# A change to a kernel

A Trainium2 kernel in raw Bass. Each change is traced through the code before it is run; then its result is given, and at the end why.

## The inputs

From the reference program:

~~~python
D_MODEL = 1024
BATCH = 1
SEQ = 512
DEPTH = 1
N_HEADS = 8
HEAD_DIM = 64
V_DIM = 2 * HEAD_DIM
QK_WIDTH = N_HEADS * 2 * HEAD_DIM
ATTN_WIDTH = N_HEADS * V_DIM
Q_BLOCK = 128
SSM_WIDTH = D_MODEL // 2
SSM_GROUP = 16
SSM_GROUPS = SSM_WIDTH // SSM_GROUP
SSM_STATE = 64
DT_MIN = 1e-3
DT_MAX = 1e-1
D_FF = 4 * D_MODEL
N_BUCKETS = 32
MAX_DISTANCE = 128
EPS = 1e-6
IN_WIDTH = 2 * QK_WIDTH + ATTN_WIDTH + SSM_WIDTH + 2 * D_MODEL
SPLITS = [QK_WIDTH, 2 * QK_WIDTH, 2 * QK_WIDTH + ATTN_WIDTH,
          2 * QK_WIDTH + ATTN_WIDTH + SSM_WIDTH,
          2 * QK_WIDTH + ATTN_WIDTH + SSM_WIDTH + D_MODEL]
kernel_name = 'hybrid_diffattn_s5_gated_block'
~~~

The reference program's inputs, by name, type and shape:

~~~text
x: float32 [1, 512, 1024]
g_mix: float32 [1, 1024]
w_in: float32 [1, 1024, 5632]
lambda_q1: float32 [1, 64]
lambda_k1: float32 [1, 64]
lambda_q2: float32 [1, 64]
lambda_k2: float32 [1, 64]
subln_g: float32 [1, 128]
rel_bias: float32 [32, 8]
ssm_a_re: float32 [1, 32, 64]
ssm_a_im: float32 [1, 32, 64]
ssm_log_dt: float32 [1, 32]
ssm_b_re: float32 [1, 32, 64, 16]
ssm_b_im: float32 [1, 32, 64, 16]
ssm_c_re: float32 [1, 32, 16, 64]
ssm_c_im: float32 [1, 32, 16, 64]
ssm_d: float32 [1, 512]
w_glu: float32 [1, 512, 2048]
w_out: float32 [1, 1024, 1024]
g_mlp: float32 [1, 1024]
w1: float32 [1, 1024, 4096]
w2: float32 [1, 4096, 1024]
g_final: float32 [1024]
~~~

## The kernel

This version passes the check below. Parts that the changes do not touch are left out, as marked.

~~~python
import math
from contextlib import ExitStack
import numpy as np
import concourse.bass as bass
from concourse import mybir
from concourse.alu_op_type import AluOpType as ALU
ACT = mybir.ActivationFunctionType
F32 = mybir.dt.float32
F32R = mybir.dt.float32r
P = 128
SEQ, D_MODEL = 512, 1024
N_HEADS, HEAD_DIM, V_DIM = 8, 64, 128
SSM_WIDTH, SSM_GROUP, SSM_GROUPS, SSM_STATE = 512, 16, 32, 64
D_FF = 4096
N_BUCKETS, MAX_DISTANCE = 32, 128
EPS = 1e-6
LAM_INIT = 0.8 - 0.6 * math.exp(-0.3 * 0)
MASKED = -1e30
TOK = SEQ // P
KT = D_MODEL // P
UT = SSM_WIDTH // P
PAIRS = SSM_GROUPS // 2
CHUNK = 8
CHUNKS = SEQ // CHUNK
TAPS = 2 * CHUNK - 1
BIAS_W = 640
FIRST_LO = 512
SKEW = 32
BLOCKS = N_HEADS * TOK
RING = 4
U_SSM, U_V, U_GA, U_QK, U_GS, U_GLU, U_OUT, U_MLP = 0, 4, 12, 20, 36, 44, 52, 60
U_BT, U_TAPS, U_DRIVE = 10, 13, 15
CHUNKS_FF, UPS, TILES = 4, 8, 4
PRODUCTS = 7
STEPS = UPS + 2 * PRODUCTS
N_UNITS = U_MLP + STEPS * CHUNKS_FF
A11, A12, A22, S1, S2, S3, S4 = range(7)
ORDER = (A11, A12, S2, S1, S3, S4, A22)
PLUS = 10
LAST_FF = CHUNKS_FF - 1
COL_Q, COL_K, COL_V, COL_U, COL_GA, COL_GS = 0, 1024, 2048, 3072, 3584, 4608
B_SCORE, B_WT, B_O, B_QK, B_GATE, B_Y, B_S, B_T = 0, 2, 3, 4, 5, 7, 4, 4
def bucket_onehot():
    rel = SEQ - 1 - np.arange(BIAS_W)
    n = np.maximum(rel, 0)
    exact = N_BUCKETS // 2
    large = exact + (np.log(np.maximum(n, 1).astype(np.float32) / np.float32(exact)).astype(np.float32)
                     / np.float32(math.log(MAX_DISTANCE / exact)) * np.float32(N_BUCKETS - exact)).astype(np.int32)
    bucket = np.where(n < exact, n, np.minimum(large, N_BUCKETS - 1))
    return ((bucket[None, :] == np.arange(N_BUCKETS)[:, None]) & (rel >= 0)[None, :]).astype(np.float32)
def build(nc, x, g_mix, w_in, lambda_q1, lambda_k1, lambda_q2, lambda_k2, subln_g, rel_bias,
# ... lines 52 to 56 left out
    def sb(name, shape, dt=F32, offset=None):
        size = 4 * int(np.prod(shape[1:]))
        if offset is None:
            offset = at["next"]
            at["next"] += (size + 31) // 32 * 32
        at[name] = offset
        return nc.alloc_sbuf_tensor_at(name, list(shape), dt, offset=offset)
    def sem(name):
        return ctx.enter_context(nc.semaphore(name))
# ... lines 66 to 72 left out
    V = sb("V", [P, TOK, D_MODEL])
    u_sb = sb("u_sb", [P, TOK, SSM_WIDTH])
    u_nat = sb("u_nat", [P, CHUNK, PAIRS, SSM_GROUP])
    BT = sb("BT", [P, PAIRS, 2, P])
    UTc = sb("UTc", [P, PAIRS, P])
    CL = sb("CL", [P, 2, PAIRS, CHUNK + 1, SSM_GROUP])
    S = sb("S", [P, 2, PAIRS, CHUNKS])
# ... lines 80 to 123 left out
    BL = sb("BL", [P, PAIRS, 2, CHUNK, SSM_GROUP], offset=at["mixA"])
# ... lines 125 to 162 left out
    ps = ctx.enter_context(nc.psum_tensor("ps", [P, 8, 512], F32))
    g1_col, g2_col, d_col = cols[:, 0:KT], cols[:, KT:2 * KT], cols[:, 2 * KT:2 * KT + UT]
    u_dram = nc.dram_tensor("u_dram", [SEQ, SSM_WIDTH], F32, kind="Internal").ap()
    y_dram = nc.dram_tensor("y_dram", [SEQ, SSM_WIDTH], F32, kind="Internal").ap()
    taps_dram = nc.dram_tensor("taps_dram", [SSM_WIDTH, TAPS * SSM_GROUP], F32, kind="Internal").ap()
    frow_dram = nc.dram_tensor("frow_dram", [N_HEADS, SKEW, BIAS_W], F32, kind="Internal").ap()
# ... lines 169 to 198 left out
    gT_hi_done = sem("gT_hi_done"); gT_lo_done = sem("gT_lo_done")
    qk_copied = sem("qk_copied"); qk_lo_done = sem("qk_lo_done")
    score_ready = sem("score_ready"); first_map = sem("first_map"); score_read = sem("score_read"); nmax_ready = sem("nmax_ready")
    exp_done = sem("exp_done"); att_step = sem("att_step"); wT_ready = sem("wT_ready")
# ... lines 203 to 208 left out
    def col_unit(w, c0):
        return w[:, c0:c0 + P].rearrange("(k p) n -> p k n", p=P)
    def row_unit(w, r0, c0):
        return w[r0:r0 + 2 * P, c0:c0 + 512].rearrange("(k p) n -> p k n", p=P)
# ... lines 213 to 228 left out
    NATS = 3 * 12
    def up_source(c, n):
        c0 = 1024 * c + P * n
        return w1[:, c0:c0 + P].rearrange("(k p) n -> p k n", p=P)
    def down_source(c, m):
        x, y = ((0, 0), (0, 1), (1, 1), (1, 0))[m // 2]
        r0 = 1024 * c + 512 * (m % 2)
        rows = w2[r0:r0 + 512, 512 * y:512 * y + 512].rearrange("(k x p) n -> x p k n", x=2, p=P)
        return rows[x]
    def raw_slot(m):
        return raw[:, m, :] if m < RING else raw2[:, m - RING, :]
    def raw_pair(m):
        return raw[:, 2 * m:2 * m + 2, :] if m < 2 else raw2[:, 2 * m - 4:2 * m - 2, :]
    B11, B12, B22, B21 = (raw_pair(m) for m in range(4))
    def raw_landed(eng, c, m, down):
        if m < RING:
            eng.wait_ge(raw_in[m], 16 * (U_MLP // RING + 2 * c + down + 1))
        else:
            eng.wait_ge(raw2_in[m - RING], 16 * (2 * c + down + 1))
    def up_unit(c, n):
        return U_MLP + STEPS * c + n
    def turn_of(c, j):
        return 7 - j if c == LAST_FF and j in (3, 4) else j
    def product_unit(c, j, i):
        return U_MLP + STEPS * c + UPS + 2 * turn_of(c, j) + i
    def product_raw(j, i):
        return (raw_slot(i), raw_slot(6 + i), raw_slot(i), T1_w[:, i, :], raw_slot(2 + i), raw_slot(4 + i),
                raw_slot(6 + i))[j]
    def up_bank(c, n):
        return (6, 7, 0, 1, 6, 7, 6, 7)[n] if c == 0 else 6 + n % 2
    def product_bank(c, j, t):
        if c == LAST_FF and j >= 5:
            return 2 * (j - 5) + t
        return (0, 6, 2, 6, 4, 6, 6)[j] + t
    def product_done(eng, c, j, t):
        if t == 0:
            eng.wait_ge(nat_ready, NATS + PRODUCTS * c + turn_of(c, j) + 1)
        else:
            eng.wait_ge(unit_used, product_unit(c, j, 1) + 1)
    def last_unit(c):
        if c < 2:
            return U_V + 4 * c + 3
        if c < 4:
            return U_GA + 4 * (c - 2) + 3
        if c < 6:
            return U_GS + 4 * (c - 4) + 3
        if c < 10:
            return U_GLU + 2 * (c - 6) + 1
        return U_OUT + 4 * (c - 10) + 3
    def qk_bank(v):
        if v == 1:
            return B_SCORE
        return (B_QK, B_GATE)[v % 2]
    HI_HI, LO_HI, HI_LO = range(3)
    SCORE_ORDER = ((2, 0, 0), (2, 1, 0), (2, 0, 1), (2, 1, 1), (2, 0, 2), (2, 1, 2),
# ... lines 284 to 286 left out
    def score_place(n, m):
        i = n % TOK
        bank, c0 = ((B_SCORE + m, 0), (5, 256 * m), (B_SCORE + m, P), (6 + m, 0))[i]
        return ps[:, bank, c0:c0 + P * (i + 1)]
    def paired(n):
        return n < TOK * (N_HEADS - 1)
    def turned_bank(n):
        return B_QK if paired(n) and n % TOK == TOK - 1 else B_WT
    def scores_needed(n):
        return TOK * (n // TOK) + (1, 4, 4, 4)[n % TOK]
    def gate_bank(c, t):
        return (B_QK, B_GATE)[t % 2] if c == 4 else t
    def ut_bank(n):
        return (6, 7, 4, 5)[n]
    def turn_y_bank(k):
        return (5, 6, 7, 4)[k]
    def turn_bank(g, k):
        if g == 2 and k >= 4:
            return k - 4
        return (B_T + k) % 8 if g == 0 else B_T + k % 4
    def wait_rows(eng, c, t):
        if t < TOK - 1:
            eng.wait_ge(nat_ready, (TOK - 1) * c + t + 1)
        else:
            eng.wait_ge(unit_used, last_unit(c) + 1)
# ... lines 312 to 315 left out
        def load_raw(u):
            if u >= RING:
                sp.wait_ge(w_lo_done, u - RING + 1)
            if u == RING:
                sp.wait_ge(first_lo, 1)
            dst = raw[:, u % RING, :]
            src = unit_source(u)
            sp.dma_start(dst.rearrange("p (k n) -> p k n", k=src.shape[1]), src).then_inc(raw_in[u % RING], 16)
        def load_bias(h):
            if h >= 2:
                sp.wait_ge(score_read, 2 * TOK * (h - 1))
            else:
                sp.wait_ge(taps_mm, 1)
                sp.wait_ge(frow_done, 16)
            for p0 in range(0, P, SKEW):
                src = bass.AP(frow_dram.tensor, h * SKEW * BIAS_W + P - 1 - p0, [[BIAS_W - 1, SKEW], [1, SEQ]])
                sp.dma_start(bias[p0:p0 + SKEW, h % 2, :], src).then_inc(bias_in[h % 2], 16)
# ... lines 333 to 351 left out
        def load_u():
            sp.wait_ge(u_stored, 16)
            for g2 in range(2):
                src = bass.AP(u_dram.tensor, 256 * g2, [[CHUNK * SSM_WIDTH, CHUNKS], [SSM_WIDTH, CHUNK], [1, 256]])
                dst = u_nat[64 * g2:64 * g2 + 64, :, :, :].rearrange("p t i h -> p t (i h)")
                sp.dma_start(dst, src).then_inc(u_loaded, 16)
        def store_taps():
            sp.wait_ge(taps_set, 2 * UT)
            sp.dma_start(taps_dram.rearrange("(b p) n -> p b n", p=P), taps[:, :, :]).then_inc(taps_stored, 16)
        def load_toep():
            sp.wait_ge(drive_mm, 2)
            sp.wait_ge(taps_stored, 16)
            row = TAPS * SSM_GROUP
            for t in range(CHUNK):
                src = bass.AP(taps_dram.tensor, SSM_GROUP * (CHUNK - 1 - t),
                              [[row, SSM_GROUP], [SSM_GROUP * row, SSM_GROUPS], [1, P]])
                sp.dma_start(toep[SSM_GROUP * t:SSM_GROUP * t + SSM_GROUP, :, :], src).then_inc(toep_in, 16)
        def cross_cl():
            sp.wait_ge(CL_done, 2)
            sp.dma_start(CLx[64:128, 0, :, :], CL[0:64, 1, :, 1:CHUNK + 1, :].rearrange("p i t h -> p i (t h)")).then_inc(CL_crossed, 16)
            sp.dma_start(CLx[0:64, 1, :, :], CL[64:128, 0, :, 1:CHUNK + 1, :].rearrange("p i t h -> p i (t h)")).then_inc(CL_crossed, 16)
        def turn_states():
            sp.wait_ge(states_done, 2)
            for g2 in range(2):
                for ri in range(2):
                    sp.dma_start(Sx[64 * ri:64 * ri + 64, g2, :, :], S[64 * g2:64 * g2 + 64, ri, :, :]).then_inc(S_turned, 16)
        def move_y():
            sp.wait_ge(y_copied, UT)
            for g2 in range(2):
                dst = bass.AP(y_dram.tensor, 256 * g2, [[CHUNK * SSM_WIDTH, CHUNKS], [SSM_WIDTH, CHUNK], [1, 256]])
                src = y_sb[64 * g2:64 * g2 + 64, :, :, :].rearrange("p t i h -> p t (i h)")
                sp.dma_start(dst, src).then_inc(y_stored, 16)
        def load_y():
            sp.wait_ge(y_stored, 32)
            sp.dma_start(y_nat[:, :, :], y_dram.rearrange("(t p) n -> p t n", p=P)).then_inc(y_loaded, 16)
# ... lines 387 to 412 left out
        def load_block(m, src):
            landed = raw_in[m] if m < RING else raw2_in[m - RING]
            sp.dma_start(raw_slot(m).rearrange("p (k n) -> p k n", k=src.shape[1]), src).then_inc(landed, 16)
# ... lines 416 to 440 left out
    N_PRM, N_CONST, N_COLS = 3, 13, 3
    def last_half(t):
        return 1 if t < 2 else 0
    def qk_lo(which, h):
        return first_qk_lo[:, which, :] if h == 0 else (q_lo, k_lo)[which][:, h % 2, :]
    def half_cols(t, which):
        h = last_half(t) if which else 1 - last_half(t)
        return slice(512 * h, 512 * h + 512)
    def gain_rows(eng, mult, t, done):
        eng.wait_ge(plus_done, PLUS * LAST_FF + 7 + t)
        mult(xg[:, t, :], x2[:, t, half_cols(t, 1)], gfin[:, half_cols(t, 1)], ALU.mult).then_inc(done, 1)
# ... lines 452 to 494 left out
        def gain_first(t):
            pool.wait_ge(x_sq, 2 * TOK + t + 2)
            nc.gpsimd.tensor_tensor(x2[:, t, half_cols(t, 0)], x2[:, t, half_cols(t, 0)], gfin[:, half_cols(t, 0)],
                                    ALU.mult).then_inc(gained, 1)
# ... lines 499 to 508 left out
    def _(act):
        def col(src):
            return src.rearrange("(k p) -> k p", p=P)
# ... lines 512 to 526 left out
        def split_hi(u):
            if u >= N_UNITS:
                return
            act.wait_ge(raw_in[u % RING], 16 * (u // RING + 1))
            if u >= RING:
                act.wait_ge(unit_used, u - RING + 1)
            nc.scalar.activation(w_hi[:, u % RING, :], raw[:, u % RING, :], ACT.Identity).then_inc(w_hi_done, 1)
        def turn_hi(g, k, gain):
            act.wait_ge(turned, KT * g + k + 1)
            kw = {} if gain is None else {"scale": gain[:, k:k + 1]}
            nc.scalar.activation(hT_hi[:, k, :], ps[:, turn_bank(g, k), :], ACT.Identity, **kw).then_inc(hT_hi_done, 1)
# ... lines 538 to 567 left out
        def copy_c():
            for ri in range(2):
                act.wait_ge(c_turned, ri + 1)
                for g2 in range(2):
                    rows = slice(64 * g2, 64 * g2 + 64)
                    src = ps[rows, 4 + ri, :].rearrange("p (t j g h) -> p (t j) g h", t=UT, g=2, h=SSM_GROUP)
                    nc.scalar.activation(c_pk[rows, ri, :, :], src[:, :, g2, :], ACT.Identity).then_inc(c_packed, 1)
        def copy_ut():
            for n in range(UT):
                act.wait_ge(ut_turned, n + 1)
                nc.scalar.activation(UTc[:, 4 * n:4 * n + 4, :].rearrange("p i c -> p (i c)"),
                                     ps[:, ut_bank(n), :], ACT.Identity).then_inc(ut_copied, 1)
        def keep_cl():
            act.wait_ge(CL_done, 2)
            for g2 in range(2):
                rows = slice(64 * g2, 64 * g2 + 64)
                nc.scalar.activation(CLx[rows, g2, :, :], CL[rows, g2, :, 1:CHUNK + 1, :].rearrange("p i t h -> p i (t h)"),
                                     ACT.Identity).then_inc(CL_kept, 1)
        def copy_bt(ri):
            for n in range(UT):
                act.wait_ge(bt_turned, UT * ri + n + 1)
                nc.scalar.activation(BT[:, 4 * n:4 * n + 4, ri, :],
                                     ps[:, B_S + n, :].rearrange("p (i s) -> p i s", i=4),
                                     ACT.Identity).then_inc(bt_copied, 1)
# ... lines 592 to 617 left out
        def copy_qk(v):
            act.wait_ge(unit_used, U_QK + v + 1)
            h = v // 2
            if h >= 2:
                act.wait_ge(score_ready, TOK * (h - 1))
            if v == 0:
                act.wait_ge(states_done, 2)
                act.wait_ge(frow_done, 16)
            dst = (q_hi, k_hi)[v % 2][:, h % 2, :]
            nc.scalar.activation(dst, ps[:, qk_bank(v), :], ACT.Identity,
                                 scale=(HEAD_DIM ** -0.5 if v % 2 == 0 else 1.0)).then_inc(qk_copied, 1)
        def exps(n):
            L = P * (n % TOK + 1)
            act.wait_ge(nmax_ready, n + 1)
            for m in range(2):
                nc.scalar.activation(Pm[:, n % 2, m, 0:L], Pm[:, n % 2, m, 0:L], ACT.Exp,
                                     bias=nmx[:, n % 2, m:m + 1],
                                     accum_out=sums[:, n % 2, m:m + 1]).then_inc(exp_done, 1)
        def copy_wT(n):
            L = P * (n % TOK + 1)
            beside = paired(n) and n % TOK == 0
            act.wait_ge(wT_ready, n + (2 if beside else 1))
            if n >= 2:
                act.wait_ge(pv_done, n - 1)
            c0 = P if paired(n) and n % TOK == 1 else 0
            nc.scalar.activation(wT[:, n % 2, 0:L], ps[:, turned_bank(n), c0:c0 + L], ACT.Identity).then_inc(wT_copied, 1)
        def copy_y(b):
            act.wait_ge(y_mm, b + 1)
            nc.scalar.activation(y_sb[:, :, 4 * b:4 * b + 4, :].rearrange("p t i h -> p i t h"),
                                 ps[:, B_Y, :].rearrange("p (i t h) -> p i t h", i=4, t=CHUNK),
                                 ACT.Identity).then_inc(y_copied, 1)
        def square_o(h):
            act.wait_ge(pv_done, TOK * (h + 1))
            for i in range(TOK):
                n = TOK * h + i
                if n >= 1:
                    act.wait_ge(o_squared, n)
                nc.scalar.activation(osq[:, :], ps[:, B_O, P * i:P * i + P], ACT.Square,
                                     scale=rinv[:, n % 8, 0:1],
                                     accum_out=ssq[:, i, h:h + 1]).then_inc(o_squared, 1)
        def gate_tanh(c, t):
            wait_rows(act, c, t)
            nc.scalar.activation(mixS[:, t, 512 * (c - 4):512 * (c - 3)], ps[:, gate_bank(c, t), :], ACT.Tanh,
                                 scale=0.5).then_inc(nat_copied, 1)
# ... lines 662 to 734 left out
        def row_stats(g, slot, half, t, before):
            act.wait_ge(x_sq, before + 1)
            nc.scalar.activation(junk[:, :], x2[:, t, 512 * half:512 * half + 512], ACT.Square,
                                 accum_out=ms[:, g, slot, t:t + 1]).then_inc(x_sq, 1)
# ... lines 739 to 746 left out
        def step_hi(g, src):
            act.wait_ge(unit_used, U_MLP + g - RING + 1)
            nc.scalar.activation(w_hi[:, g % RING, :], src, ACT.Identity).then_inc(w_hi_done, 1)
        def up_hi(c, n):
            if c < CHUNKS_FF:
                raw_landed(act, c, n, 0)
                step_hi(STEPS * c + n, raw_slot(n))
        def product_hi(c, j, i):
            if j in (0, 1, 5):
                raw_landed(act, c, (0, 6, None, None, None, 4)[j] + i, 1)
            else:
                act.wait_ge({2: t2_sum, 3: t1_sum, 4: t3_sum, 6: t4_sum}[j], {2: 16, 3: 32, 4: 32, 6: 16}[j] * (c + 1))
            step_hi(product_unit(c, j, i) - U_MLP, product_raw(j, i))
        def square_f(c, n):
            q = TILES * c + n // 2
            act.wait_ge(f_relu, UPS * c + n + 1)
            if q >= 2:
                act.wait_ge(f_lo_done, 3 * (q - 1))
            nc.scalar.activation(fs[:, q % 2, n % 2, :], fr[:, n % 2, :], ACT.Square).then_inc(f_sq, 1)
        def f_hi(c, n):
            q, b = n // 2, (n // 2) % 2
            act.wait_ge(f_sq, UPS * c + n + 1)
            if n % 2 == 0:
                out, src = fa_hi[:, A11, q, :], fs[:, b, 0, 0:256]
            else:
                out, src = fa_hi[:, A12:A22 + 1, q, :], fs[:, b, 1, :].rearrange("p (a t) -> p a t", a=2)
            nc.scalar.activation(out, src, ACT.Identity).then_inc(f_hi_done, 1)
        def sums_hi(c, q):
            act.wait_ge(f_sum, 4 * (TILES * c + q + 1))
            nc.scalar.activation(fa_hi[:, S1:S4 + 1, q, :], fsum[:, :, :], ACT.Identity).then_inc(f_hi_done, 1)
# ... lines 777 to 784 left out
        def scale_out(t):
            act.wait_ge(x_rstd, TOK + t + 1)
            act.wait_ge(gained, t + 1)
            nc.scalar.activation(x2[:, t, half_cols(t, 0)], x2[:, t, half_cols(t, 0)], ACT.Identity,
                                 scale=rstd[:, 2, t:t + 1]).then_inc(out_ready, 1)
        def last_stats(t):
            act.wait_ge(plus_done, PLUS * LAST_FF + 7 + t)
            row_stats(2, 1, last_half(t), t, 3 * TOK + t)
            act.wait_ge(x_sq, 3 * TOK + t + 2)
            act.wait_ge(x_rt, TOK + 2)
            nc.scalar.activation(ms[:, 2, 1, t:t + 1], ms[:, 2, 1, t:t + 1], ACT.Sqrt,
                                 bias=ms[:, 2, 0, t:t + 1], scale=1.0 / D_MODEL).then_inc(x_rt, 1)
# ... lines 797 to 847 left out
    def _(dve):
        steps = [0]
        def link(ins):
            steps[0] += 1
            ins.then_inc(prep, 1)
        def settle():
            dve.wait_ge(prep, steps[0])
        TT, TS, STT = nc.vector.tensor_tensor, nc.vector.tensor_scalar, nc.vector.scalar_tensor_tensor
        def turn_lo(g, k, gain):
            dve.wait_ge(hT_hi_done, KT * g + k + 1)
            src, hi = ps[:, turn_bank(g, k), :], hT_hi[:, k, :].bitcast(F32)
            if gain is None:
                ins = TT(hT_lo[:, k, :], src, hi, ALU.subtract)
            else:
                ins = STT(out=hT_lo[:, k, :], in0=src, scalar=gain[:, k:k + 1], in1=hi,
                          op0=ALU.mult, op1=ALU.subtract)
            ins.then_inc(hT_lo_done, 1)
# ... lines 865 to 879 left out
        def prow(i):
            return prm[:, i, :]
        lo_next = [U_V]
        def split_lo(n=1):
            for _ in range(n):
                u = lo_next[0]
                lo_next[0] += 1
                if u == U_V:
                    dve.wait_ge(w_lo_done, U_V)
                dve.wait_ge(w_hi_done, u + 1)
                TT(w_lo[:, u % RING, :], raw[:, u % RING, :], w_hi[:, u % RING, :].bitcast(F32),
                   ALU.subtract).then_inc(w_lo_done, 1)
        def split_lo_to(u):
            split_lo(max(0, u - lo_next[0]))
        A_RE, A_IM, A_DT, TH, MAG, COS, SIN, TURNS, RED, ABS, LR, LI, DEN, T0, T1, CR, CI = range(17)
        dt_b = dtt[:, 1, :].unsqueeze(2).to_broadcast([PAIRS, 2, SSM_STATE])
        def by_group(i):
            return prow(i).rearrange("i (two s) -> i two s", two=2)
# ... lines 898 to 909 left out
        BIG = 1.5 * 2.0 ** 23
# ... lines 911 to 964 left out
        M_MAG, M_COS, M_SIN, M_CR, M_CI = (mag[:, k, :] for k in range(5))
# ... lines 966 to 975 left out
        def times(out_re, out_im, a_re, a_im, b_re, b_im, n):
            t = [pwt[:, k, 0:n, :] for k in range(4)]
            link(TT(t[0], a_re, b_re, ALU.mult))
            link(TT(t[1], a_im, b_im, ALU.mult))
            link(TT(t[2], a_re, b_im, ALU.mult))
            link(TT(t[3], a_im, b_re, ALU.mult))
            settle()
            link(TT(out_re, t[0], t[1], ALU.subtract))
            link(TT(out_im, t[2], t[3], ALU.add))
            settle()
# ... lines 986 to 1120 left out
        def chunks(ap):
            return ap.rearrange("p (i c) -> p i c", c=CHUNKS)[:, :, 0:CHUNKS - 1]
# ... lines 1123 to 1125 left out
        def gate_a(c):
            for t in range(TOK):
                dve.wait_ge(nat_copied, TOK * (2 + c) + t + 1)
                g = mixA[:, t, 512 * c:512 * c + 512].rearrange("p (h v) -> p h v", v=V_DIM)
                STT(out=g, in0=g, scalar=1.0, in1=gsub[:, :].unsqueeze(1).to_broadcast([P, 4, V_DIM]),
                    op0=ALU.add, op1=ALU.mult).then_inc(gates_done, 1)
        def lo_qk(v):
            dve.wait_ge(qk_copied, v + 1)
            if v == 2:
                dve.wait_ge(S_turned, 64)
            h, src = v // 2, ps[:, qk_bank(v), :]
            if v % 2 == 0:
                ins = STT(out=qk_lo(0, h), in0=src, scalar=HEAD_DIM ** -0.5, in1=q_hi[:, h % 2, :].bitcast(F32),
                          op0=ALU.mult, op1=ALU.subtract)
            else:
                ins = TT(qk_lo(1, h), src, k_hi[:, h % 2, :].bitcast(F32), ALU.subtract)
            ins.then_inc(qk_lo_done, 1)
        split_lo_to(U_QK + 2)
        gate_a(0)
# ... lines 1145 to 1148 left out
        def pre(n):
            h, i = n // TOK, n % TOK
            L = P * (i + 1)
# ... lines 1152 to 1162 left out
        def post(n):
            L = P * (n % TOK + 1)
            dve.wait_ge(exp_done, 2 * n + 2)
            nc.vector.reciprocal(rinv[:, n % 8, :], sums[:, n % 2, :]).then_inc(att_step, 1)
            dve.wait_ge(att_step, 3 * n + 1)
            STT(out=cfac[:, n % 2, :], in0=rinv[:, n % 8, 1:2], scalar=sums[:, n % 2, 0:1], in1=nlam[:, 0:1],
                op0=ALU.mult, op1=ALU.mult).then_inc(att_step, 1)
            dve.wait_ge(att_step, 3 * n + 2)
            STT(out=Pm[:, n % 2, 0, 0:L], in0=Pm[:, n % 2, 1, 0:L], scalar=cfac[:, n % 2, :],
                in1=Pm[:, n % 2, 0, 0:L], op0=ALU.mult, op1=ALU.add).then_inc(att_step, 1)
        def gate_o(h):
            dve.wait_ge(o_squared, TOK * (h + 1))
            if h == 0:
                dve.wait_ge(gates_done, 2 * TOK)
            for i in range(TOK):
                n = TOK * h + i
                g = mixA[:, i, V_DIM * h:V_DIM * h + V_DIM]
                STT(out=g, in0=ps[:, B_O, P * i:P * i + P], scalar=rinv[:, n % 8, 0:1], in1=g,
                    op0=ALU.mult, op1=ALU.mult).then_inc(o_gated, 1)
# ... lines 1182 to 1204 left out
        def gate_s(c):
            for t in range(TOK):
                dve.wait_ge(nat_copied, TOK * (4 + c) + t + 1)
                g = mixS[:, t, 512 * c:512 * c + 512]
                TS(g, g, 0.25, 0.25, ALU.mult, ALU.add).then_inc(gates_done, 1)
# ... lines 1210 to 1251 left out
        def add_chunk(c, index):
            for t in range(TOK):
                wait_rows(dve, c, t)
                cols = slice(512 * (c % 2), 512 * (c % 2) + 512)
                TT(x2[:, t, cols], x2[:, t, cols], ps[:, t, :], ALU.add).then_inc(nat_added, 1)
# ... lines 1257 to 1265 left out
        def step_lo(g, src):
            dve.wait_ge(w_hi_done, U_MLP + g + 1)
            TT(w_lo[:, g % RING, :], src, w_hi[:, g % RING, :].bitcast(F32), ALU.subtract).then_inc(w_lo_done, 1)
        def up_lo(c, n):
            if c < CHUNKS_FF:
                step_lo(STEPS * c + n, raw_slot(n))
        def product_lo(c, j, i):
            step_lo(product_unit(c, j, i) - U_MLP, product_raw(j, i))
        def relu_f(c, n):
            dve.wait_ge(unit_used, up_unit(c, n) + 1)
            dve.wait_ge(f_sq, max(0, UPS * c + n - 1))
            STT(out=fr[:, n % 2, :], in0=ps[:, up_bank(c, n), :], scalar=0.0, in1=rows_rstd[:, :],
                op0=ALU.max, op1=ALU.mult).then_inc(f_relu, 1)
        def f_lo(c, n):
            q, b = n // 2, (n // 2) % 2
            if n % 2 == 0:
                op, src = slice(A11, A11 + 1), fs[:, b, 0:1, 0:256]
            else:
                op, src = slice(A12, A22 + 1), fs[:, b, 1, :].rearrange("p (a t) -> p a t", a=2)
            dve.wait_ge(f_hi_done, 3 * (TILES * c + q) + n % 2 + 1)
            TT(fa_lo[:, op, q, :], src, fa_hi[:, op, q, :].bitcast(F32), ALU.subtract).then_inc(f_lo_done, 1)
        def sums_f(c, q):
            b, done = q % 2, 4 * (TILES * c + q)
            a11, a21, a12, a22 = (fs[:, b, x, 256 * t:256 * t + 256] for x, t in ((0, 0), (0, 1), (1, 0), (1, 1)))
            s1, s2, s3, s4 = (fsum[:, k, :] for k in range(4))
            dve.wait_ge(f_sq, UPS * c + 2 * q + 2)
            dve.wait_ge(f_lo_done, 3 * (TILES * c + q))
            TT(s1, a22, a21, ALU.subtract).then_inc(f_sum, 1)
            TT(s3, a11, a21, ALU.subtract).then_inc(f_sum, 1)
            dve.wait_ge(f_sum, done + 1)
            STT(out=s2, in0=s1, scalar=-1.0, in1=a11, op0=ALU.mult, op1=ALU.subtract).then_inc(f_sum, 1)
            dve.wait_ge(f_sum, done + 3)
            TT(s4, a12, s2, ALU.add).then_inc(f_sum, 1)
        def sums_lo(c, q):
            dve.wait_ge(f_hi_done, 3 * (TILES * c + q) + 3)
            TT(fa_lo[:, S1:S4 + 1, q, :], fsum[:, :, :], fa_hi[:, S1:S4 + 1, q, :].bitcast(F32),
               ALU.subtract).then_inc(f_lo_done, 1)
        def plus(c, j, t, row, side, before):
            product_done(dve, c, j, t)
            dve.wait_ge(plus_done, max(0, before))
            cols = slice(512 * side, 512 * side + 512)
            TT(x2[:, row, cols], x2[:, row, cols], ps[:, product_bank(c, j, t), :],
               ALU.subtract if j == 3 else ALU.add).then_inc(plus_done, 1)
        def plus_p2(c):
            for t in range(2):
                plus(c, 1, t, t, 0, PLUS * (c - 1) + 1 + t)
        def plus_p5(c):
            for t in range(2):
                plus(c, 3, t, t, 1, PLUS * (c - 1) + 7 + t)
                plus(c, 3, t, 2 + t, 1, PLUS * (c - 1) + 4 + 2 * t)
        def last_p5(side):
            for t in range(2):
                dve.wait_ge(c12_joined if side == 0 else c22_joined, t + 1)
                plus(LAST_FF, 3, t, 2 * side + t, 1, 0)
        def plus_p3(c, t):
            plus(c, 5, t, t, 1, PLUS * c + (5 + t if c == LAST_FF else 3 + 2 * t))
        def plus_p4(c, t):
            if c == LAST_FF:
                dve.wait_ge(c21_joined, t + 1)
            plus(c, 6, t, 2 + t, 0, PLUS * (c - 1) + 9 + t)
        def join_p1():
            for t in range(2):
                product_done(dve, LAST_FF, 0, t)
                dve.wait_ge(plus_done, PLUS * LAST_FF + 1 + t)
                TT(x2[:, t, 0:512], x2[:, t, 0:512], ps[:, t, :], ALU.add).then_inc(p1_joined, 1)
        def join_p6():
            for t in range(2):
                product_done(dve, LAST_FF, 2, t)
                dve.wait_ge(whole_set, t + 1)
                TT(whole[:, t, :], whole[:, t, :], ps[:, 2 + t, :], ALU.add).then_inc(p6_joined, 1)
            for t in range(2):
                dve.wait_ge(p6_joined, t + 1)
                dve.wait_ge(plus_done, PLUS * (LAST_FF - 1) + 7 + t)
                TT(x2[:, t, 512:1024], x2[:, t, 512:1024], whole[:, t, :], ALU.subtract).then_inc(c12_joined, 1)
        def join_p7():
            for t in range(2):
                product_done(dve, LAST_FF, 4, t)
                dve.wait_ge(c12_joined, t + 1)
                TT(whole[:, t, :], whole[:, t, :], ps[:, 4 + t, :], ALU.add).then_inc(p7_joined, 1)
            for t in range(2):
                dve.wait_ge(p7_joined, t + 1)
                dve.wait_ge(plus_done, PLUS * (LAST_FF - 1) + 4 + 2 * t)
                TT(x2[:, 2 + t, 512:1024], x2[:, 2 + t, 512:1024], whole[:, t, :], ALU.subtract).then_inc(c22_joined, 1)
        def row_rstd(t):
            dve.wait_ge(x_rt, TOK + 2 + t + 1)
            nc.vector.reciprocal(rstd[:, 2, t:t + 1], ms[:, 2, 1, t:t + 1]).then_inc(x_rstd, 1)
            dve.wait_ge(x_rstd, TOK + t + 1)
        def finish_row(t):
            row_rstd(t)
            cols = half_cols(t, 1)
            STT(out=x2[:, t, cols], in0=x2[:, t, cols], scalar=rstd[:, 2, t:t + 1], in1=gfin[:, cols],
                op0=ALU.mult, op1=ALU.mult).then_inc(out_ready_hi, 1)
# ... lines 1358 to 1443 left out
    def _(pe):
        def mm3(dst, a_hi, a_lo, b_hi, b_lo, start, stop):
            nc.tensor.matmul(dst, a_hi, b_hi, start=start, stop=False)
            nc.tensor.matmul(dst, a_hi, b_lo, start=False, stop=False)
            return nc.tensor.matmul(dst, a_lo, b_hi, start=False, stop=stop)
        def col_mm(u, bank, ks):
            for k in ks:
                c = slice(P * k, P * k + P)
                mm = mm3(ps[:, bank, :], w_hi[:, u % RING, c], w_lo[:, u % RING, c],
                         hT_hi[:, k, :], hT_lo[:, k, :], k == 0, k == KT - 1)
            return mm
# ... lines 1455 to 1472 left out
        def unit_done(mm):
            mm.then_inc(unit_used, 1)
        COPIED = {0: 0, 1: 1, 2: 2, 3: 3, 4: 4, 5: 5, 6: 6, 8: 7}
        ADDED = {7: 0, 9: 1, 10: 2, 11: 3}
        def nat_free(c, t):
            if c == 0:
                pe.wait_ge(hT_lo_done, KT)
            elif c == 4:
                if t == 0:
                    pe.wait_ge(qk_lo_done, 2 * N_HEADS)
                    pe.wait_ge(wT_copied, TOK * (N_HEADS - 1))
                elif t == 1:
# ... lines 1485 to 1487 left out
            elif c == 5:
                if t < B_WT:
                    pe.wait_ge(score_read, 2 * BLOCKS)
                elif t == B_WT:
                    pe.wait_ge(wT_copied, BLOCKS)
                else:
                    pe.wait_ge(o_gated, BLOCKS)
            elif c - 1 in COPIED:
                pe.wait_ge(nat_copied, TOK * COPIED[c - 1] + t + 1)
            else:
                pe.wait_ge(nat_added, TOK * ADDED[c - 1] + t + 1)
        def turn(g, ks, src, ready, count):
            pe.wait_ge(ready, count)
            for k in ks:
                if k >= 4:
                    pe.wait_ge(hT_lo_done, KT * g + k - 3)
                elif g == 1:
                    pe.wait_ge(qk_copied, 2 * N_HEADS)
                    pe.wait_ge(nat_copied, 5 * TOK)
                    pe.wait_ge(gelu_done, UT)
                elif g == 2:
                    pe.wait_ge(hT_lo_done, 2 * KT)
                for t in range(TOK):
                    mm = nc.tensor.transpose(ps[:, turn_bank(g, k), P * t:P * t + P], src[:, t, P * k:P * k + P],
                                             ident[:, :])
                mm.then_inc(turned, 1)
        def turn_x(t, k):
            dst, src = ps[:, turn_bank(0, k), P * t:P * t + P], mixA[:, t, P * k:P * k + P]
            if t == TOK - 1:
                return nc.tensor.matmul(dst, src, x_diag[:, :], start=True, stop=True)
            return nc.tensor.transpose(dst, src, ident[:, :])
        pe.wait_ge(ident_set, 2)
        for t in range(TOK):
            pe.wait_ge(x_scaled, t + 1)
            for k in range(KT - 1):
                mm = turn_x(t, k)
                if t == TOK - 1:
                    mm.then_inc(turned, 1)
            if t == 0:
                pe.wait_ge(cols_in, 16 * N_COLS)
                nc.tensor.transpose(ps[:, turn_bank(0, KT - 1), 0:2 * KT + UT], cols_nat[:, :],
                                    ident[0:2 * KT + UT, 0:2 * KT + UT]).then_inc(cols_turned, 1)
        pe.wait_ge(cols_copied, 1)
        for t in range(TOK):
            mm = turn_x(t, KT - 1)
        mm.then_inc(turned, 1)
        pe.wait_ge(first_lo, 1)
        for u in range(U_SSM, U_V):
            pe.wait_ge(w_lo_done, u + 1)
            for t in range(TOK):
                if u == U_SSM:
                    pe.wait_ge(hT_lo_done, t + 1)
                for k in (2 * u, 2 * u + 1):
                    if t == 0:
                        pe.wait_ge(hT_lo_done, k + 1)
                    tc_, wc = slice(P * t, P * t + P), slice(512 * (k % 2), 512 * (k % 2) + 512)
                    mm = mm3(ps[:, B_S + t, :], hT_hi[:, k, tc_], hT_lo[:, k, tc_], w_hi[:, u, wc], w_lo[:, u, wc],
                             k == 0, k == KT - 1)
                if t == TOK - 1:
                    unit_done(mm)
                elif u == U_V - 1:
                    mm.then_inc(u_ready, 1)
        def turn_prm():
            pe.wait_ge(prm_ready, 1)
            pe.wait_ge(u_copied, 1)
            for n, row in enumerate((4, 5, 6, 15, 16)):
                mm = nc.tensor.transpose(ps[:, 4, PAIRS * n:PAIRS * n + PAIRS], prm[:, row, :],
                                         ident[0:PAIRS, 0:PAIRS])
            mm.then_inc(prm_turned, 1)
        def bias_row():
            pe.wait_ge(consts_in, 16 * N_CONST)
            pe.wait_ge(u_copied, 3)
            nc.tensor.matmul(ps[0:N_HEADS, 5, :], rb[:, :], oneh[:, 0:512], start=True, stop=True)
            nc.tensor.matmul(ps[0:N_HEADS, 6, 0:BIAS_W - 512], rb[:, :], oneh[:, 512:BIAS_W], start=True,
                             stop=True).then_inc(frow_mm, 1)
        def turn_c():
            for ri in range(2):
                if ri == 0:
                    pe.wait_ge(prm_copied, 1)
                else:
                    pe.wait_ge(frow_out, 2)
                for ut in range(UT):
                    mm = nc.tensor.transpose(ps[:, 4 + ri, P * ut:P * ut + P],
                                             c_nat[:, ri, ut, :, :].rearrange("p a s -> p (a s)"), ident[:, :])
                mm.then_inc(c_turned, 1)
        def turn_u():
            pe.wait_ge(u_paired, 1)
            for n in range(UT):
                if n == 0:
                    pe.wait_ge(frow_out, 2)
                elif n == 1:
                    pe.wait_ge(u_copied, TOK)
                else:
                    pe.wait_ge(c_packed, 2 * n - 2)
                for j in range(4):
                    mm = nc.tensor.transpose(ps[:, ut_bank(n), P * j:P * j + P], u_pairs[:, 4 * n + j, :, :].rearrange("p t h -> p (t h)"),
                                             ident[:, :])
                mm.then_inc(ut_turned, 1)
        def turn_bl(ri):
            pe.wait_ge(BL_done, ri + 1)
            for n in range(UT):
                if ri:
                    pe.wait_ge(bt_copied, n + 1)
                else:
                    pe.wait_ge(ut_copied, UT)
                for j in range(4):
                    mm = nc.tensor.transpose(ps[:, B_S + n, P * j:P * j + P],
                                             BL[:, 4 * n + j, ri, :, :].rearrange("p t h -> p (t h)"), ident[:, :])
                mm.then_inc(bt_turned, 1)
        def kernel_taps():
            pe.wait_ge(bb_spread, 4)
            pe.wait_ge(CL_done, 2)
            pe.wait_ge(bt_copied, UT + 1)
            for i in range(PAIRS):
                q, b = i % 4, i // 4
                for ri in range(2):
                    mm = nc.tensor.matmul(ps[32 * q:32 * q + 32, B_S, P * b:P * b + P], bbd[:, ri, i, :],
                                          CL[:, ri, i, 0:CHUNK, :].rearrange("p t h -> p (t h)"),
                                          start=(ri == 0), stop=(ri == 1), tile_position=(0, 32 * q))
            mm.then_inc(taps_mm, 1)
        def drive():
            pe.wait_ge(bt_copied, 2 * UT)
            pe.wait_ge(taps_set, 1)
            for ri in range(2):
                for i in range(PAIRS):
                    for g2 in range(2):
                        half = slice(64 * g2, 64 * g2 + 64)
                        mm = nc.tensor.matmul(ps[half, B_S + 2 * ri + i // 8, 64 * (i % 8):64 * (i % 8) + 64],
                                              BT[:, i, ri, half], UTc[:, i, half], start=True, stop=True,
                                              tile_position=(0, 64 * g2))
                mm.then_inc(drive_mm, 1)
        def readouts(b):
            if b == 0:
                pe.wait_ge(S_turned, 64)
                pe.wait_ge(CL_kept, 2)
                pe.wait_ge(CL_crossed, 32)
                pe.wait_ge(toep_in, 16 * CHUNK)
            pe.wait_ge(score_read, 2 * TOK * (b + 1))
            for i in range(4 * b, 4 * b + 4):
                for g2 in range(2):
                    half = slice(64 * g2, 64 * g2 + 64)
                    nc.tensor.matmul(ps[half, B_Y, P * (i % 4):P * (i % 4) + P], UTc[:, i, half],
                                     toep[:, 2 * i + g2, :], start=True, stop=False, tile_position=(0, 64 * g2))
                for g2 in range(2):
                    half = slice(64 * g2, 64 * g2 + 64)
                    mm = nc.tensor.matmul(ps[half, B_Y, P * (i % 4):P * (i % 4) + P], Sx[:, g2, i, :],
                                          CLx[:, g2, i, :], start=False, stop=True, tile_position=(0, 64 * g2))
            mm.then_inc(y_mm, 1)
        def turn_y():
            pe.wait_ge(y_ordered, TOK)
            pe.wait_ge(y_copied, UT)
            for k in range(UT):
                if turn_y_bank(k) in (B_QK, B_GATE):
                    pe.wait_ge(nat_copied, 5 * TOK)
                else:
                    pe.wait_ge(score_read, 2 * BLOCKS)
                for t in range(TOK):
                    rows = y_rows[:, t, 4 * k:4 * k + 4, :, :].rearrange("p i g h -> p (i g h)")
                    mm = nc.tensor.transpose(ps[:, turn_y_bank(k), P * t:P * t + P], rows, ident[:, :])
                mm.then_inc(y_turned, 1)
        for u in range(U_V, U_QK):
            row_unit_mm(u, (u - U_V) // 4, (u - U_V) % 4, 4, hT_hi, hT_lo, None, 0)
            if u == U_V:
                turn_prm()
                bias_row()
            if u == U_V + 1:
                turn_c()
            if u == U_V + 3:
                turn_u()
            if u == U_BT:
                turn_bl(0)
            if u == U_BT + 1:
                turn_bl(1)
            if u == U_TAPS:
                kernel_taps()
            if u == U_DRIVE:
                drive()
        def qk_part(v, ks):
            u = U_QK + v
            if ks[0] == 0:
                pe.wait_ge(w_lo_done, u + 1)
                if v == 1:
                    pe.wait_ge(nat_copied, 3 * TOK + 1)
                elif v % 2:
                    pe.wait_ge(qk_lo_done, v - 1)
                    pe.wait_ge(score_read, 2 * TOK * (v // 2 - 1) + 4)
                elif v:
                    pe.wait_ge(qk_lo_done, v - 1)
                    if v >= 4:
                        pe.wait_ge(wT_copied, TOK * (v // 2 - 1))
                else:
                    pe.wait_ge(drive_read, 4)
            mm = col_mm(u, qk_bank(v), ks)
            if ks[-1] == KT - 1:
                unit_done(mm)
        for v in range(2):
            qk_part(v, range(KT))
        def scores(h):
            if h == 0:
                pe.wait_ge(nat_copied, 4 * TOK)
                pe.wait_ge(qk_lo_done, 2)
            else:
                pe.wait_ge(qk_copied, 2 * h + 2)
                pe.wait_ge(score_read, 2 * TOK * h)
            for i, m, part in SCORE_ORDER:
                if (i, m, part) == (2, 0, LO_HI):
                    pe.wait_ge(qk_lo_done, 2 * h + 1)
                if (i, m, part) == (2, 0, HI_LO):
                    pe.wait_ge(qk_lo_done, 2 * h + 2)
                if (i, m, part) == (1, 1, HI_HI):
                    pe.wait_ge(first_map, h + 1)
                if (i, m, part) == (TOK - 1, 1, HI_HI) and 1 <= h <= UT:
                    pe.wait_ge(y_copied, h)
                rows = slice(HEAD_DIM * m, HEAD_DIM * m + HEAD_DIM)
                q = qk_lo(0, h) if part == LO_HI else q_hi[:, h % 2, :]
                k = qk_lo(1, h) if part == HI_LO else k_hi[:, h % 2, :]
                mm = nc.tensor.matmul(score_place(TOK * h + i, m), q[rows, P * i:P * i + P], k[rows, 0:P * (i + 1)],
                                      start=(part == HI_HI), stop=(part == HI_LO))
                if (i, m, part) == (1, 0, HI_LO):
                    mm.then_inc(first_map, 1)
                if (i, m, part) == (0, 0, HI_LO):
                    mm.then_inc(score_ready, 1)
            mm.then_inc(score_ready, 3)
        def turn_w(n):
            pe.wait_ge(att_step, 3 * n + 3)
            i = n % TOK
            if paired(n) and i == TOK - 1:
                pe.wait_ge(qk_lo_done, 2 * (n // TOK) + 3)
            elif n and not (paired(n) and i == 1):
                pe.wait_ge(wT_copied, n)
            c0 = P if paired(n) and i == 1 else 0
            for j in range(i + 1):
                mm = nc.tensor.transpose(ps[:, turned_bank(n), c0 + P * j:c0 + P * j + P], Pm[:, n % 2, 0, P * j:P * j + P],
                                         ident[:, :])
            mm.then_inc(wT_ready, 1)
        def pv(n):
            h, i = n // TOK, n % TOK
            pe.wait_ge(wT_copied, n + 1)
            if i == 0 and h:
                pe.wait_ge(o_gated, TOK * h)
            for j in range(i + 1):
                mm = nc.tensor.matmul(ps[:, B_O, P * i:P * i + P], wT[:, n % 2, P * j:P * j + P],
                                      V[:, j, V_DIM * h:V_DIM * h + V_DIM], start=(j == 0), stop=(j == i))
            mm.then_inc(pv_done, 1)
        def gate_tile(t):
            nat_free(4, t)
            for r in range(4):
                u = U_GS + r
                pe.wait_ge(w_lo_done, u + 1)
                for k2 in range(2):
                    k = 2 * r + k2
                    tc_, wc = slice(P * t, P * t + P), slice(512 * k2, 512 * k2 + 512)
                    mm = mm3(ps[:, gate_bank(4, t), :], hT_hi[:, k, tc_], hT_lo[:, k, tc_], w_hi[:, u % RING, wc],
                             w_lo[:, u % RING, wc], k == 0, k == KT - 1)
                if t == TOK - 1:
                    unit_done(mm)
            if t < TOK - 1:
                mm.then_inc(nat_ready, 1)
        for h in range(N_HEADS - 1):
            a = TOK * h
            if h == 0:
                qk_part(2, range(0, 2))
            scores(h)
            if h:
                pv(a - 2)
                pv(a - 1)
            qk_part(2 * h + 2, range(0 if h else 2, KT))
            turn_w(a)
            turn_w(a + 1)
            qk_part(2 * h + 3, range(KT))
            pv(a)
            pv(a + 1)
            turn_w(a + 2)
            turn_w(a + 3)
            if h < UT:
                readouts(h)
        for n in range(TOK * (N_HEADS - 1), BLOCKS):
            if n % TOK == 0:
                scores(N_HEADS - 1)
                pv(n - 2)
                pv(n - 1)
            gate_tile(n % TOK)
            if n % TOK:
                pv(n - 1)
            turn_w(n)
        row_unit_mm(U_GS + 4, 5, 0, 4, hT_hi, hT_lo, None, 0, range(0, 1))
        pv(BLOCKS - 1)
        row_unit_mm(U_GS + 4, 5, 0, 4, hT_hi, hT_lo, None, 0, range(1, 2))
        turn_y()
        for u in range(U_GS + 4, U_GLU):
            row_unit_mm(u, 5, u - U_GS - 4, 4, hT_hi, hT_lo, None, 0, range(2, TOK) if u == U_GS + 4 else range(TOK))
        for u in range(U_GLU, U_OUT):
            n = u - U_GLU
            row_unit_mm(u, 6 + n // 2, n % 2, 2, gT_hi, gT_lo, gT_lo_done, 0)
            if n == 5:
                turn(1, range(0, 4), mixA, mixed_done, 16)
        for u in range(U_OUT, U_MLP):
            n = u - U_OUT
            if n == 1:
                row_unit_mm(u, 10, 1, 4, hT_hi, hT_lo, hT_lo_done, KT, range(0, 2))
                turn(1, range(4, 8), mixA, mixed_done, 32)
                row_unit_mm(u, 10, 1, 4, hT_hi, hT_lo, hT_lo_done, KT, range(2, TOK))
            else:
                row_unit_mm(u, 10 + n // 4, n % 4, 4, hT_hi, hT_lo, hT_lo_done, KT)
            if n == 6:
                turn(2, range(0, 4), x2, nat_added, 3 * TOK)
        def spread_rstd():
            pe.wait_ge(diag_set, 1 + TOK)
            for t in range(TOK):
                mm = nc.tensor.matmul(ps[:, 2, P * t:P * t + P], ones[:, :], diag[:, t, :], start=True, stop=True)
            mm.then_inc(rstd_spread, 1)
        def up(c, n):
            u, bank = up_unit(c, n), up_bank(c, n)
            pe.wait_ge(w_lo_done, u + 1)
            if c == 0 and n < 4:
                pe.wait_ge(hT_lo_done, 2 * KT + (3, 4, 5, 6)[n])
            elif c == 0:
                pe.wait_ge(f_relu, (0, 0, 0, 0, 1, 2, 5, 6)[n])
            elif n < 2:
                pe.wait_ge(plus_done, PLUS * (c - 1) + 9 + n)
            else:
                pe.wait_ge(f_relu, UPS * c + n - 1)
            for k in range(KT):
                if c == 0 and n == 0:
                    if k == 4:
                        turn(2, range(4, 8), x2, nat_added, 4 * TOK)
                    pe.wait_ge(hT_lo_done, 2 * KT + k + 1)
                w = slice(P * k, P * k + P)
                mm = mm3(ps[:, bank, :], w_hi[:, u % RING, w], w_lo[:, u % RING, w], hT_hi[:, k, :], hT_lo[:, k, :],
                         k == 0, k == KT - 1)
            unit_done(mm)
        def product(c, j):
            op = ORDER[j]
            if j:
                pe.wait_ge(f_lo_done, 3 * TILES * c + (11 if j == 1 else 12))
            for t in range(2):
                bank, rows = product_bank(c, j, t), slice(P * t, P * t + P)
                if c == 0 and j in (0, 2, 4):
                    if j == 0:
                        pe.wait_ge(f_relu, 3 + t)
                    elif j == 2:
                        pe.wait_ge(rows_rstd_set, 1)
                    else:
                        pe.wait_ge(hT_lo_done, 2 * KT + t + 1)
                if j == 1:
                    pe.wait_ge(f_relu, UPS * c + 7 + t)
                elif j == 3:
                    pe.wait_ge(plus_done, PLUS * c + 1 + t)
                elif j == 5 and c < LAST_FF:
                    pe.wait_ge(plus_done, PLUS * c + 4 + 2 * t)
                elif j == 5:
                    pe.wait_ge(p1_joined, t + 1)
                    pe.wait_ge(whole_set, t + 1)
                elif j == 6 and c < LAST_FF:
                    pe.wait_ge(plus_done, PLUS * c + 7 + t)
                elif j == 6:
                    pe.wait_ge(p6_joined, t + 1)
                for i in range(2):
                    u = product_unit(c, j, i)
                    if t == 0:
                        pe.wait_ge(w_lo_done, u + 1)
                    for k2 in range(2):
                        q, w = 2 * i + k2, slice(512 * k2, 512 * k2 + 512)
                        if j == 0 and t == 0:
                            pe.wait_ge(f_lo_done, 3 * (TILES * c + q) + 1)
                        ends = j in (1, 3, 5, 6) or c == LAST_FF
                        begins = q == 0 and (j in (1, 3, 5, 6) or c == 0)
                        mm = mm3(ps[:, bank, :], fa_hi[:, op, q, rows], fa_lo[:, op, q, rows],
                                 w_hi[:, u % RING, w], w_lo[:, u % RING, w], begins, ends and q == TILES - 1)
                    if t == 1:
                        unit_done(mm)
                if t == 0:
                    mm.then_inc(nat_ready, 1)
        for c in range(CHUNKS_FF):
            for n in range(UPS):
                up(c, n)
                if c == 0 and n == 1:
                    spread_rstd()
            for j in range(PRODUCTS):
                product(c, turn_of(c, j))
    ctx.close()
_INS = ['x', 'g_mix', 'w_in', 'lambda_q1', 'lambda_k1', 'lambda_q2', 'lambda_k2', 'subln_g', 'rel_bias',
        'ssm_a_re', 'ssm_a_im', 'ssm_log_dt', 'ssm_b_re', 'ssm_b_im', 'ssm_c_re', 'ssm_c_im', 'ssm_d',
        'w_glu', 'w_out', 'g_mlp', 'w1', 'w2', 'g_final']
def kernel(**inputs):
    import concourse.bacc as bacc
    from concourse.bass_utils import run_bass_kernel_spmd
    nc = bacc.Bacc("TRN2", target_bir_lowering=False, num_devices=1)
    arrays, args = {}, []
    given = {name: np.ascontiguousarray(inputs[name]) for name in _INS}
    given["onehot"] = bucket_onehot()
    for name, a in given.items():
        arrays[f"in_{name}"] = a
        ap = nc.dram_tensor(f"in_{name}", a.shape, mybir.dt.from_np(a.dtype), kind="ExternalInput").ap()
        args.append(ap[0] if name in ("w_in", "w_glu", "w_out", "w1", "w2") else ap)
    out = nc.dram_tensor("out", (1, SEQ, D_MODEL), F32, kind="ExternalOutput").ap()
    build(nc, *args, out)
    r = run_bass_kernel_spmd(nc, [arrays], core_ids=[0])
    return r.results[0]["out"]
~~~

## The check

Each version is built for the chip and then run in the instruction-level simulator with its race detector on. The run must end, and the outputs must be finite and agree with the reference within bounds. A version can fail by a data race, a semaphore race, a deadlock, NaN or inf, wrong values, a read of memory that it has not written, or a refusal by the build. The simulator fills memory that was never written with NaN and refuses most reads of bytes that still belong to an earlier tile.

## Change 1, to the kernel above

~~~diff
--- before.py
+++ after.py
@@ -1685,7 +1685,7 @@
         def scores(h):
             if h == 0:
                 pe.wait_ge(nat_copied, 4 * TOK)
-                pe.wait_ge(qk_lo_done, 2)
+                pe.wait_ge(qk_copied, 2)
             else:
                 pe.wait_ge(qk_copied, 2 * h + 2)
                 pe.wait_ge(score_read, 2 * TOK * h)
~~~

### Trace

1. The diff has one hunk. In `scores(h)` on the tensor engine, the `h == 0` branch waits for `qk_copied >= 2` in place of `qk_lo_done >= 2`. The semaphores touched are `qk_copied` (raised by the scalar engine in `copy_qk`) and `qk_lo_done` (raised by the vector engine in `lo_qk`). The PSUM involved is what `scores(0)` writes through `score_place`, and the SBUF involved is q_hi, k_hi and first_qk_lo. No shape or operand changes.

2. Operand readiness for HI_HI. For h = 0, `copy_qk(0)` writes q_hi[:, 0, :] and `copy_qk(1)` writes k_hi[:, 0, :], each with `.then_inc(qk_copied, 1)`. These are in-order instructions of one engine, so the value 2 covers both copies. The first matmul of SCORE_ORDER, (2, 0, 0), reads only q_hi and k_hi. Its inputs are therefore ready under the new wait.

3. Operand readiness for the low parts. Does a LO_HI or HI_LO matmul read first_qk_lo too early? At (2, 0, LO_HI) the loop executes `pe.wait_ge(qk_lo_done, 2 * h + 1)`, which is 1, so first_qk_lo[:, 0] is written. At (2, 0, HI_LO) it waits for 2, so first_qk_lo[:, 1] is written. The printed start of the order is (2,0,0), (2,1,0), (2,0,1), (2,1,1), (2,0,2), (2,1,2), so both waits precede the reads. SBUF closes at those two lines.

4. PSUM under the first matmul. `score_place(2, 0)` has i = 2, so the bank is `B_SCORE + 0` = 0, columns 128 to 511, all 128 partitions, with start=True. `qk_bank(1)` returns B_SCORE, so the key projection of head 0 also lies in ps[:, 0, 0:512]. Its two readers are `copy_qk(1)` on the scalar engine and `lo_qk(1)` on the vector engine, the latter through `TT(qk_lo(1, h), src, k_hi[:, h % 2, :].bitcast(F32), ALU.subtract)` with src = ps[:, 0, :].

5. What orders the second reader before the overwrite? `lo_qk(1)` begins with `dve.wait_ge(qk_copied, 2)`. The tensor engine now passes on the same value. Both the vector read of bank 0 and the matmul write of bank 0 are released by the same increment, so neither is ordered after the other by it. The former `qk_lo_done >= 2` was the direct order.

6. Other waits in front of that matmul. `nat_copied >= 16` comes from the scalar engine and says nothing about `lo_qk(1)`. Before `scores(0)` the tensor engine runs `qk_part(2, range(0, 2))`. That waits for `qk_lo_done >= v - 1` = 1, met by `lo_qk(0)` alone, and for `w_lo_done >= U_QK + 2 + 1` = 23. Its six matmuls write bank 4 and take time but give no order.

7. Could `w_lo_done >= 23` cover `lo_qk(1)` indirectly? The count 23 comes from the split of unit 22. `split_lo_to(U_QK + 2)` stops after unit 21, so unit 22 is split later, either in the four left-out lines after `gate_a(0)` or beyond. If that split stands after `lo_qk(1)` on the vector queue, the order might survive. Those lines are not visible. The split of unit 22 needs only w_hi of unit 22, which needs `unit_used >= 19`, so nothing forces it behind `lo_qk(1)`. Placing two k steps of unit 22 ahead of `scores(0)` fills time only when that unit can be ready before `qk_lo_done` reaches 2, which points to the split standing first. No printed line supplies the lost order.

8. The scalar side of bank 0 is safe, because `qk_copied >= 2` means `copy_qk(1)` has completed its read.

9. The other score positions for h = 0. (2, 1, HI_HI) writes bank 1, which no head-0 projection uses. The waits at (2, 0, LO_HI) and (2, 0, HI_LO) come after the first write of bank 0, so they cannot protect it. From h = 1 on, the keys use bank 5 through `(B_QK, B_GATE)[v % 2]`, and that branch is unchanged.

10. Hang check. `qk_copied` reaches 2 before `lo_qk(1)` can finish, so the new wait is weaker than the old one and creates no cycle. No increment moves, and `qk_copied` and `qk_lo_done` are each raised by the compute instructions of one engine, so neither gets an ambiguous source.

11. Weighing. The Trainium skill's PSUM page says that a TensorE write and a VectorE read on the same bank and quadrant at once raise a collision, and that semaphores must guard by bank. Here the very bytes also overlap: columns 128 to 511 may be overwritten while the low part of K is being formed, which could also spoil values. The unordered pair is met first. The forecast is a data race on PSUM bank 0 between the first HI_HI matmul of `scores(0)` and `lo_qk(1)`, with the unseen place of unit 22's split as the remaining doubt.

Verdict before the run: it fails with a data race (chance of passing: 11 in 100).

### Result

The version failed with a data race.

~~~text
PsumBankConflict: PSUM bank conflict (core 0): PE WRITE(ps) and the earlier DVE READ(ps) both use PSUM bank 0, partitions 0-31, and nothing orders them: the earlier instruction is DVE instruction #230 and engine PE is only synchronized with DVE instructions through #229.
Prior Instruction I-2248 : DVE TensorTensor wait:S[qk_copied]>=2 out=[dt.float32r@first_qk_lo_113_set+512:[[1024, 128], [1, 512]]] in=[dt.float32@ps_set:[[4096, 128], [1, 512]], dt.float32@k_hi_64_set:[[1024, 128], [1, 512]]] op=AluOpType.subtract  update:S[qk_lo_done]++1
Current Instruction I-4483 :  PE Matmult wait:S[qk_copied]>=2 out=[dt.float32@ps_set+128:[[4096, 128], [1, 384]]] in=[dt.float32r@k_hi_64_set:[[1024, 64], [1, 384]], dt.float32r@q_hi_63_set+256:[[1024, 64], [1, 128]]] start_tensor_calc=True stop_tensor_calc=False tile_size=(64, 128) tile_position=(0, 0) 
~~~

## Trying a fix

Step 5 found it: PE I-4483, the (2, 0, HI_HI) write of bank 0, and DVE #230 (I-2248), `lo_qk(1)`, both wait for `qk_copied` 2. Bank 0 needs `qk_lo_done` 2; bank 1 does not, so (2, 1, HI_HI) can go first.

~~~diff
--- before.py
+++ after.py
@@ -1690,5 +1690,8 @@
                 pe.wait_ge(qk_copied, 2 * h + 2)
                 pe.wait_ge(score_read, 2 * TOK * h)
-            for i, m, part in SCORE_ORDER:
+            order = SCORE_ORDER[1::-1] + SCORE_ORDER[2:] if h == 0 else SCORE_ORDER
+            for i, m, part in order:
+                if h == 0 and (i, m, part) == (2, 0, HI_HI):
+                    pe.wait_ge(qk_lo_done, 2)
                 if (i, m, part) == (2, 0, LO_HI):
                     pe.wait_ge(qk_lo_done, 2 * h + 1)
~~~

The bank 0 write again follows `lo_qk(1)`, while one matmul keeps the early start on `qk_copied`. That matmul reads only q_hi and k_hi and writes bank 1, whose last natural tiles `nat_copied` 16 covers. No increment moves, and `lo_qk(1)` waits for nothing the tensor engine issues later. Each group still begins with its HI_HI part in its own bank. The remaining risk is an unseen earlier vector reader of bank 1, which #229 makes unlikely. Chance of passing: 94 in 100.

The patched version passed the check.

The pass confirms that one head-0 matmul can start on `qk_copied` before `lo_qk(1)` finishes; the patched version was not run on a chip. It cures the fault. Change 1 let four matmuls of `scores(0)` start before `qk_lo_done` reaches 2; the patch keeps this for one and gives it up for (2, 0, HI_HI) and the LO_HI parts of (2, 0) and (2, 1). Swap and wait were tested only together. The forecast's "in its own bank" is false: groups (0, m) and (2, m) share a bank, at separate columns, and so do (1, 0) and (1, 1). The part (2, 1, LO_HI) writes bank 1 and needs only `qk_lo_done` 1, so the patch holds it back longer than the fault asks.

## Why change 1 failed

The deciding rule comes from the Trainium skill's PSUM page: accesses by two engines to one bank and quadrant must be kept apart by a semaphore. Before the change the wait at the head of `scores(0)` did this, because its increment sits on the reading instruction itself. A run on a chip could go wrong (not tried): an overlap raises `PSUM_COLLISION` and mostly gives the reader wrong data, and an early overwrite would corrupt the low part of K.

The trace in hindsight. The forecast of the trace was right, and step 5 decided it.

Step 7 guessed at left-out lines when it leaned towards that split standing first. The failing run settles the doubt: had the split stood behind `lo_qk(1)` on the vector queue, the wait for `w_lo_done >= 23` would have ordered the read before the overwrite.

Step 9 notes that (2, 1, HI_HI) writes a bank which no head-0 projection uses. The patched version rests on that.

To carry over. When a wait before a PSUM overwrite is moved to another semaphore, list every access by another engine that may still be under way in that bank and quadrant. Check that the new count, or another wait ahead of the write, implies that each of them has finished, and not merely that the new matmul's inputs are ready.
